# A change to a kernel

A Trainium2 kernel in raw Bass. Each change is traced through the code before it is run; then its result is given, and at the end why.

## The inputs

From the reference program:

~~~python
D_MODEL = 1024
BATCH = 1
SEQ = 512
DEPTH = 1
D_PLE = 256
HEAD_DIM = 64
ROPE_DIM = HEAD_DIM // 4
ROPE_THETA = 500000.0
N_HEADS_A = 8
N_HEADS_B = 8
WIDTH_A = N_HEADS_A * HEAD_DIM
WIDTH_B = N_HEADS_B * HEAD_DIM
N_IDX_HEADS = 8
IDX_DIM = 64
TOPK_MAX = 256
Q_BLOCK = 128
EPS = 1e-6
NEG = -1e30
SPLITS = (WIDTH_A, HEAD_DIM, HEAD_DIM, WIDTH_A,
          N_IDX_HEADS * IDX_DIM, IDX_DIM, N_IDX_HEADS,
          WIDTH_B, WIDTH_B, WIDTH_B, N_HEADS_B, WIDTH_B)
D_IN = sum(SPLITS)
DEPTH_2 = 2
GRID_W = 64
CTX_LEN = 256
D_MIX = D_MODEL
BRANCH_W = D_MIX // 2
A_HEADS = 8
A_QK = BRANCH_W // (2 * A_HEADS)
A_V = 2 * A_QK
CONV_W = 3
C_HEADS = 8
C_HEAD_DIM = BRANCH_W // C_HEADS
NA_KH = 8
NA_KW = 16
D_GROUPS = 8
D_GROUP_W = BRANCH_W // D_GROUPS
ROPE_BASE = 10000.0
N_EVEN = (DEPTH_2 + 1) // 2
N_ODD = DEPTH_2 // 2
EVEN_IN = 8 * BRANCH_W
ODD_IN = 6 * BRANCH_W
_drawn_inputs = setup_inputs
def setup_inputs(seed=0):
    out = dict(first_inputs(seed))
    for name, value in second_inputs(seed + 1).items():
        if name != "x":
            out[name + "_2"] = value
    return out
def setup_inputs(seed=0):
    import zlib
    import numpy as np
    out = dict(_drawn_inputs(seed))
    spreads = {}
    factors = {'g_post': 13.034,
     'g_ple': 17.108,
     'lam_a_2': 64.0,
     'subln_a_2': 34.301,
     'rpb_c_2': 38.17,
     'b_mod_2': 7.485,
     'norm_pre_2': 2.787,
     'norm_post_2': 3.896}
    for name, (base, spread) in spreads.items():
        noise = np.random.default_rng([zlib.crc32(name.encode()), seed]).standard_normal(out[name].shape)
        drawn = base * np.exp(spread * noise) if base else spread * noise
        out[name] = __import__('jax').numpy.asarray(drawn.astype(out[name].dtype))
    for name, factor in factors.items():
        out[name] = (out[name] * factor).astype(out[name].dtype)
    return out
~~~

## The kernel

This version passes the check below. Parts that the changes do not touch are left out, as marked.

~~~python
from contextlib import ExitStack
import numpy as np
import concourse.bass as bass
from concourse import mybir
F32 = mybir.dt.float32
F32R = mybir.dt.float32r
ALU = mybir.AluOpType
ACT = mybir.ActivationFunctionType
AX = mybir.AxisListType
P = 128
S = 512
L = 256
D = 1024
NK = D // P
ST = S // P
LT = L // P
HEADS = 8
TOPK = S // 4
EPS = 1e-6
NEG = -1e30
# ... lines 21 to 35 left out
GUEST = {host: mod for host, mod in zip(HOSTS, MODS)}
# ... lines 37 to 46 left out
COL = {}
# ... lines 48 to 55 left out
def constants():
    i = np.arange(P)
    ident = np.eye(P)
# ... lines 59 to 90 left out
def lay_out(a):
# ... lines 92 to 143 left out
    bias = np.full((HEADS, 2, 64, 14, 64), NEG, f)
# ... lines 145 to 158 left out
class Attention:
    def __init__(self, tiles, keys, maps, wide):
        self.tiles, self.keys, self.maps, self.wide = tiles, keys, maps, wide
        self.duos = [(pair, t) for pair in range(HEADS // 2) for t in range(tiles)]
        self.steps = 2 * len(self.duos)
    def tile(self, i):
        return self.duos[i // 2][1]
    def next_preps(self, i):
        pair, at = divmod(i, 2 * self.tiles)
        at -= 2 * self.tiles - 2 if self.maps == 2 else 2
        return (pair + 1, at) if at in (0, 1) and pair + 1 < HEADS // 2 else None
def build(nc, dram, out):
    with ExitStack() as ctx:
        def sb(name, shape, dt=F32):
            return ctx.enter_context(nc.sbuf_tensor(name, shape, dt))
        def sem(name):
            return ctx.enter_context(nc.semaphore(name))
        XH, XL = (sb(n, [P, NK, S], F32R) for n in ("x_high", "x_low"))
        CH, CL = (sb(n, [P, NK, L], F32R) for n in ("ctx_high", "ctx_low"))
        BH, BL = (sb(n, [P, 4, S], F32R) for n in ("b_high", "b_low"))
        KH, KL = (sb(n, [P, 4, S + L], F32R) for n in ("k_high", "k_low"))
        QM = sb("q_masked", [P, 4, 2, S], F32R)
        CT = sb("decay", [HEADS, 2, S], F32R)
        MASKR = sb("mask_r", [P, 2, P], F32R)
        WH, WL = (sb(n, [P, ROOM, 512], F32R) for n in ("w_high", "w_low"))
        RAW = sb("w_raw", [P, 2, 4, 512])
        MX = sb("mod_x", [P, NK, 4], F32R)
        SQC = sb("squares_sb", [P, len(SQ), P])
        TAB = sb("tables_sb", [P, 2, S])
        COLS = sb("cols_sb", [P, N_COLS])
        SEL = sb("sel_sb", [4, 2 + 2 * P])
        SM = sb("small", [P, 96])
        MC = sb("mod_cols", [P, 2, 16, 2])
        MROW, GROW = (sb(n, [4, 2, 512]) for n in ("mod_rows", "gate_rows"))
        LAM = sb("lam_sb", [P, 4 * 32])
        AR_COLS = 12352
        AR = sb("arena", [P, AR_COLS])
        CHA, CLA = (t[:, :, :].rearrange("p (a two) n -> p a (two n)", two=2) for t in (CH, CL))
        def arena(at, *shape):
            n = int(np.prod(shape))
            assert at + n <= AR_COLS, (at, shape)
            v = AR[:, at:at + n]
            if len(shape) == 2:
                v = v.rearrange("p (a b) -> p a b", a=shape[0])
            if len(shape) == 3:
                v = v.rearrange("p (a b c) -> p a b c", a=shape[0], b=shape[1])
            return v
        PS = ctx.enter_context(nc.psum_tensor("psum", [P, 8 * 512], F32))
        BANK = [PS[:, 512 * b:512 * b + 512] for b in range(8)]
        square = lambda name: SQC[:, SQ[name], :]
        col = lambda name, k=0: COLS[:, COL[name][0] + k:COL[name][0] + k + 1]
        ident = square("ident")
# ... lines 211 to 215 left out
        def sig(name):
            if name not in named:
                named[name] = sem(name)
            return named[name]
        def tile_in(t):
            return sig(f"x_in{t}" if t < ST else f"ctx_in{t - ST}")
        before, begun = {}, {}
        def stage(kind, name, n):
            if (kind, name) not in begun:
                begun[kind, name] = before.get(kind, 0)
# ... lines 226 to 231 stand in the diff
            eng.wait_ge(bank_full[b], n + 1)
            return BANK[b]
        def consumed(eng, key):
            b, n = fills[key]
            eng.wait_ge(bank_free[b], n + 1)
        def frees(ins, key):
            ins.then_inc(bank_free[fills[key][0]], 1)
        block = ctx.enter_context(nc.Block())
# ... lines 240 to 273 left out
        A_X = arena(0, ST, D)
# ... lines 275 to 280 left out
        A_WI = arena(7712, 4, 8)
        A_QI = arena(7744, 4, S)
        A_SCW = arena(7744, 3, S)
        A_SC = arena(9792, 3, S)
        A_R = arena(11328, 2, S)
        A_KF = arena(3328, 2, S)
# ... lines 287 to 296 left out
        M_MG = arena(0, 16, S)
        M_O = arena(0, ST, D)
        M_X = arena(4096, ST, D)
        M_PIN = arena(8192, ST, 256)
# ... lines 301 to 309 stand in the diff
        E_QCP = arena(2048, 2, S)
        E_V = arena(3072, LT + ST, 512)
        E_KF = arena(6144, 4, S)
        E_R = arena(8192, 2, S)
        E_P = arena(6144, 4, S + L)
        E_PT = arena(9216, 4, S + L)
# ... lines 316 to 318 left out
        E_Z, E_ZC = arena(3072, 4, S), arena(5120, 4, L)
        E_Y, E_YC = arena(6144, 4, S), arena(8192, 4, L)
        E_ZCP, E_YCP = arena(5120, 2, S), arena(8192, 2, S)
        pair = lambda t: t.rearrange("p (a n) -> p a n", a=2)
        E_ROW = arena(3072, 2, D)
        E_BROW, E_NROW = arena(9216, D), arena(10240, D)
        E_O = arena(6144, ST + LT, D)
        E_X = arena(0, 3, D)
# ... lines 327 to 336 left out
        N_ROW = arena(2048, D)
        N_BROW, N_NROW = arena(4096, D), arena(5120, D)
        N_O = arena(8192, ST, D)
        N_X = arena(3072, 3, D)
        gate_row = lambda layer, i: (MROW if layer else GROW)[:, i % 2, :]
        PAIR_BIAS = lambda h: N_B[:, h % 2, :]
# ... lines 343 to 345 left out
        def _(pe):
# ... lines 347 to 360 left out
            def next_bank(key):
                turn[0] += 1
                return open_bank(key, (turn[0] - 1) % 8)
            def fills_bank(mm, key):
                mm.then_inc(bank_full[fills[key][0]], 1)
            used, tied = [0], {}
            by_k = lambda hi, lo, n: [(hi[:, k, :], lo[:, k, :]) for k in range(n)]
            X, C, B, CA, MXS = (by_k(*p) for p in ((XH, XL, NK), (CH, CL, NK), (BH, BL, 4), (CHA, CLA, 4), (MX, MX, NK)))
            split = lambda name: lambda k: pe.wait_ge(sig(name), k + 1)
            turned = lambda name: lambda k: consumed(pe, (name, k))
            due = []
            def unit(chunk, k, x, c=None):
# ... lines 373 to 377 left out
                for i, (kind, j, a, b) in enumerate(spec):
                    key = (chunk, i)
                    acc = next_bank(key) if k == 0 else BANK[fills[key][0]]
                    hi, lo = (c if kind.endswith("c") else x)[k]
# ... lines 382 to 398 left out
                    for n, (l, r) in enumerate(passes):
                        mm = pe.matmul(o, l, r, start=(k == 0 and n == 0 and kind != "fc"),
# ... lines 401 to 403 left out
                if k < len(units) - 1:
                    used[0] += 1
                    mm.then_inc(w_used, 1)
# ... lines 407 to 410 left out
            def turn_due():
                while due:
                    layer, i = due.pop()
                    consumed(pe, (f"mod{layer}_{i}", 0))
                    acc = next_bank(("modT", layer, i))
                    for j in range(4):
                        mm = pe.matmul(acc[:, 2 * j:2 * j + 2], MROW[:, i % 2, P * j:P * j + P], SEL[:, 0:2],
                                       start=True, stop=True)
                    fills_bank(mm, ("modT", layer, i))
            def gemm(chunk, x, c=None, ready=None):
                n = len(UNITS[chunk])
                for k in range(n):
                    if ready:
                        ready(k)
                    unit(chunk, k, x, c)
                    if chunk in GUEST:
                        unit("mod%d_%d" % GUEST[chunk], k, MXS)
                    if k == min(3, n - 2):
                        turn_due()
                if chunk in GUEST and GUEST[chunk][1] < 4:
                    due.append(GUEST[chunk])
            def turns(name, tiles, src, n_k):
                for k in range(n_k):
                    acc = next_bank((name, k))
# ... lines 435 to 440 stand in the diff
                    acc = next_bank((name, i))
                    fills_bank(pe.matmul(acc[:, :], square(perm), q, start=True, stop=True), (name, i))
            def scores(key, bank, prep, t, kh, kl, extra=()):
                pe.wait_ge(sig("qm"), prep + 1)
                qh, ql = (QM[:, slot_of(prep), n, P * t:P * t + P] for n in range(2))
                n_keys = kh.shape[-1]
                acc = (open_bank if n_keys <= 512 else open_two)(key, bank)
                for c0 in range(0, n_keys, 512):
                    part = slice(c0, min(c0 + 512, n_keys))
                    passes = [(qh, kh[:, part], c0), (ql, kh[:, part], c0), (qh, kl[:, part], c0), *extra]
                    for n, (l, r, c) in enumerate(passes):
                        mm = pe.matmul(acc[:, c:c + r.shape[-1]], l, r, start=n == 0, stop=n == len(passes) - 1)
                fills_bank(mm, key)
                qm_last[prep] = key
            def attention(name, keys_of, v_of, p_of, pt_of, extra=lambda head, t, w: ()):
# ... lines 456 to 462 left out
                def turn(i):
# ... lines 464 to 467 left out
                    for c in range(0, n, 4):
                        key = (name, "T", i, c)
                        acc = open_bank(key, 4 + (i % 2 if a.wide <= 512 else c // 4))
                        for kt in range(c, min(n, c + 4)):
                            mm = pe.transpose(acc[:, P * (kt - c):P * (kt - c) + P],
                                              p_of(i)[:, P * kt:P * kt + P], ident)
                        fills_bank(mm, key)
                def values(i):
# ... lines 476 to 486 left out
                    acc = BANK[fills[key][0]]
                    for kt in range(*((0, middle) if half == 0 else (middle, n))):
                        for hh in range(2):
                            mm = pe.matmul(acc[64 * hh:64 * hh + 64, 0:P], v_of(2 * pr + hh, kt),
# ... lines 491 to 507 left out
                        values(i)
                        score(i + lead, 1)
                turn(a.steps - 1)
                for i in range(a.steps, a.steps + 3):
                    values(i)
            pe.wait_ge(sig("consts_in"), 16 * 5)
            pe.wait_ge(sig("xn"), ST)
            turns("xT", ST, A_X, NK)
            gemm("keys", X, ready=turned("xT"))
            gemm("qi", X)
            gemm("qa", X)
            rotate("rope_a", ROPE_A, "perm_a")
            pe.wait_ge(sig("ki_split"), 1)
            for h in range(HEADS):
                for t in range(1, ST):
# ... lines 523 to 525 left out
            gemm("qb", X)
            gemm("kb", X)
            gemm("vb", X)
# ... lines 529 to 537 left out
            def decay(head, t, w):
                one = MASKR[0:HEADS, 0, head:head + 1].broadcast_to((HEADS, P))
# ... lines 540 to 543 left out
            gemm("ga", X)
            gemm("gb", X)
            gemm("ma0", X)
            gemm("ma1", X)
            gemm("ba0", CA, ready=split("oa_lo"))
            gemm("ba1", CA)
            gemm("mb0", X)
            gemm("mb1", X)
            gemm("bb0", B, ready=split("ob_lo"))
            gemm("bb1", B)
            gemm("wo0", X, ready=split("mrg_lo"))
            gemm("wo1", X)
            pe.wait_ge(sig("p_in"), 16)
            turns("pT", ST, M_PIN, 2)
            gemm("ple0", B, ready=turned("pT"))
            gemm("ple1", B)
# ... lines 560 to 565 stand in the diff
                for i in (4, 5):
                    consumed(pe, (f"mod{layer}_{i}", 0))
                    for v in range(2 - layer):
                        key = ("modG", layer, i, v)
# ... lines 570 to 580 stand in the diff
            gemm("e_v", X, C)
            pe.wait_ge(sig("ke_lo"), 4)
            for j in range(2):
                consumed(pe, ("e_k", 4 + j))
            for i in range(ST + LT):
# ... lines 586 to 591 left out
            for i in range(6):
                pe.wait_ge(sig("sq"), i + 1)
                acc = next_bank(("ms", i))
                fills_bank(pe.matmul(acc[:, :], square("ones_blk"), E_SQ[:, i, :], start=True, stop=True),
                           ("ms", i))
            for chunk in ("e_ga", "cb", "ub", "bb", "gc"):
                gemm(chunk, X, C)
            gate_rows(0)
            mixed = [(BH[:, k, :], BL[:, k, :]) for k in range(4)] + X[4:]
# ... lines 601 to 612 stand in the diff
                consumed(pe, ("n_k", i))
            for i in range(ST + LT):
                consumed(pe, ("n_v", i))
            attention("n", keys, lambda head, kt: N_V[:, kt, 64 * head:64 * head + 64],
                      lambda i: N_P[:, i % 3, :], lambda d, hh, kt: N_PT[:, 2 * (d % 2) + hh, P * kt:P * kt + P])
            for chunk in ("gn", "ud", "gd"):
                gemm(chunk, X)
            gemm("dft0", B, ready=turned("ud"))
            gemm("dft1", B)
            for j in range(4):
                for i in range(2):
                    consumed(pe, (f"dft{i}", j))
                acc = next_bank(("fmix", j))
# ... lines 626 to 642 left out
        def _(sp):
            for t in range(ST):
                sp.dma_start(A_X[:, t, :], dram["x"][P * t:P * t + P, :]).then_inc(sig(f"x_in{t}"), 16)
            sp.dma_start(SQC[:, :, :], dram["squares"].rearrange("a p n -> p a n")).then_inc(sig("consts_in"), 16)
            sp.dma_start(COLS[:, :], dram["cols"]).then_inc(sig("consts_in"), 16)
            sp.dma_start(TAB[:, :, :], dram["tables"][0:2].rearrange("a p n -> p a n")).then_inc(sig("consts_in"), 16)
            sp.dma_start(SEL[:, :], dram["sel"]).then_inc(sig("consts_in"), 16)
            sp.dma_start(LAM[:, :], dram["lam"].broadcast_to((P, P))).then_inc(sig("consts_in"), 16)
            for g in range(N_GRANULES):
# ... lines 652 to 654 left out
                sp.dma_start(RAW[:, g % 2, :, :].rearrange("p a n -> p (a n)"),
                             dram["stream"][g]).then_inc(raw_in[g % 2], 16)
        SSQ, NEGMAX, ROWSUM, RINV, TOP8 = 0, 16, 24, 32, 40
        scr = lambda c, n=1: SM[:, c:c + n]
        @block.scalar
        def _(act):
            at = [0]
            def high(upto):
                while at[0] <= min(upto, N_UNITS - 1):
# ... lines 664 to 668 left out
                    act.copy(WH[:, u % ROOM, :], RAW[:, (u // 4) % 2, u % 4, :]).then_inc(w_hi, 1)
                    at[0] += 1
            def ahead(chunk):
                high(UNITS[chunk][-1] + ROOM - 1)
            def link(ins):
                n = act_step[0] = act_step[0] + 1
# ... lines 675 to 687 stand in the diff
                   .then_inc(root_made, 1)
            def guest_rows(host):
                layer, i = GUEST[host]
                key = (f"mod{layer}_{i}", 0)
                ps = filled(act, key)
                if (layer, i) in ((0, 4), (0, 5)):
# ... lines 694 to 701 left out
            def prep(name, head, m, q, mask, width=S):
# ... lines 703 to 705 left out
                act.activation(QM[:, slot_of(p), 0, 0:width], q, ACT.Copy, scale=mask).then_inc(sig("qm_hi"), 1)
# ... lines 707 to 711 left out
            for n in range(2):
                act.copy(MASKR[:, n, :], SQC[:, n, :]).then_inc(sig("mask_r"), 1)
            high(2)
            for k in range(NK):
                ps = filled(act, ("xT", k))
                act.activation(XH[:, k, :], ps[:, :], ACT.Copy, scale=col("g_pre", k)).then_inc(sig("xT_hi"), 1)
# ... lines 718 to 724 left out
            act.activation(W1, W1, ACT.Exp, scale=-1.0).then_inc(sig("f_exp"), 1)
# ... lines 726 to 728 left out
            act.copy(CT[:, 0, :], A_F[0:HEADS, 1, :]).then_inc(sig("ct_hi"), 1)
# ... lines 730 to 734 left out
            for i in range(2):
                act.wait_ge(sig("rope_a_out"), i + 1)
                act.copy(BH[:, i, :], A_KF[:, i, :]).then_inc(sig("ki_hi"), 1)
# ... lines 738 to 755 left out
            for j in range(4):
                ps = filled(act, ("kb", j))
                act.copy(KH[:, j, 0:S], ps[:, :]).then_inc(sig("kb_hi"), 1)
# ... lines 759 to 823 left out
            for c, name, hi in (("ga", "oa", CHA), ("gb", "ob", BH)):
# ... lines 825 to 831 left out
                for j in range(4):
                    act.wait_ge(sig(f"{name}_g"), j + 1)
                    q = A_QA if c == "ga" else A_QB
                    act.copy(hi[:, j, :], q[:, j, :]).then_inc(sig(f"{name}_hi"), 1)
            act.wait_ge(sig("ob_lo"), 4)
            for half, name in enumerate(("ma", "mb")):
# ... lines 838 to 844 left out
                for c in range(2):
                    ahead(f"{('ba', 'bb')[half]}{c}")
                    if half:
                        for j in range(4 * c, 4 * c + 4):
                            act.wait_ge(sig("mrg"), j + 1)
                            act.copy(XH[:, j, :], M_MG[:, 8 + j, :]).then_inc(sig("mrg_hi"), 1)
            act.wait_ge(sig("mrg_lo"), 8)
            for t in range(ST):
                act.dma_start(M_X[:, t, :], dram["x"][P * t:P * t + P, :]).then_inc(sig(f"x_in{t}"), 16)
            act.dma_start(M_PIN[:, :, :], dram["p"].rearrange("(t p) n -> p t n", p=P)).then_inc(sig("p_in"), 16)
            for r, v in enumerate((M_GPOST, M_GPLE)):
                act.dma_start(v, dram["rows"][r:r + 1, :].broadcast_to((P, D))).then_inc(sig("norm_rows_in"), 16)
            ahead("wo0")
            for t in range(ST):
                ps = filled(act, ("wo0", t))
                frees(act.copy(M_O[:, t, 0:512], ps[:, :]), ("wo0", t))
# ... lines 861 to 864 left out
                consumed(act, ("wo0", t))
                consumed(act, ("wo1", t))
            rms("o", ST, lambda t: M_O[:, t, :], o_ready, M_JUNK)
            for k in range(2):
# ... lines 869 to 874 stand in the diff
                    ps = filled(act, (f"ple{c}", t))
                    frees(act.copy(M_O[:, t, 512 * c:512 * c + 512], ps[:, :]), (f"ple{c}", t))
# ... lines 877 to 883 stand in the diff
                    ps = filled(act, (f"pg{c}", t))
                    if i >= 2:
                        act.wait_ge(sig("ge"), i - 1)
# ... lines 887 to 906 stand in the diff
                ps = filled(act, ("e_q", i))
                q = E_QT[:, i, :] if i < 4 else E_QCP[:, i - 4, :]
                frees(act.activation(q, ps[:, :], ACT.Copy, scale=32 ** -0.5), ("e_q", i))
            ahead("e_k")
            for i in range(6):
                ps = filled(act, ("e_k", i))
                if i < 4:
                    frees(act.copy(E_KF[:, i, :], ps[:, :]), ("e_k", i))
                else:
                    p = 2 * (i - 4)
                    act.copy(KH[:, p:p + 2, 0:L], pair(ps)).then_inc(sig("kc_hi"), 1)
# ... lines 918 to 921 left out
            for j in range(4):
                act.wait_ge(sig("rope_e_out"), 5 + j)
                act.copy(KH[:, j, L:L + S], E_KF[:, j, :]).then_inc(sig("ke_hi"), 1)
            def exps_two(name):
                def f(i, t, m):
# ... lines 927 to 931 left out
                    frees(act.activation(E_P[:, 2 * (i % 2) + m, 0:w], PS[:, 512 * b:512 * b + w], ACT.Exp,
                                         bias=scr(NEGMAX + c), accum_out=scr(ROWSUM + c)), key)
# ... lines 934 to 957 left out
            def high_mixed(gated, x_tiles, c_pairs):
                for p in range(2):
                    act.wait_ge(sig(gated), 5 + p)
                    for hi, q in (x_tiles[2 * p], x_tiles[2 * p + 1], c_pairs[p]):
                        act.copy(hi, q).then_inc(sig("mix_hi"), 1)
# ... lines 963 to 975 left out
            act.dma_start(E_BROW, dram["rows"][4:5, :].broadcast_to((P, D))).then_inc(sig("gate_rows0_in"), 16)
            act.dma_start(E_NROW, dram["rows"][2:3, :].broadcast_to((P, D))).then_inc(sig("gate_rows0_in"), 16)
            act.wait_ge(sig("x2_out"), 16 * ST)
            for t in range(3):
                src = dram["x2"][P * t:P * t + P, :]
                act.dma_start(E_X[:, t, :], src).then_inc(tile_in(t), 16)
            act.wait_ge(sig("row0"), 4)
            ahead("eo0")
            for c in range(2):
                if c:
                    ahead("eo1")
                for t in range(ST + LT - 2 * c):
                    ps = filled(act, (f"eo{c}", t))
                    frees(act.copy(E_O[:, t, 512 * c:512 * c + 512], ps[:, :]), (f"eo{c}", t))
            def e_ready(t):
# ... lines 991 to 1014 stand in the diff
                p = 2 * (i - 4)
                hi, k = (KH[:, i, 0:S], ps) if i < 4 else (KH[:, p:p + 2, S:S + L], pair(ps))
                act.copy(hi, k).then_inc(sig("nk_hi"), 1)
            ahead("n_v")
            for t in range(ST):
                ps = filled(act, ("n_v", t))
                frees(act.copy(N_V[:, t, :], ps[:, :]), ("n_v", t))
            def exps_n(i, t, m):
# ... lines 1023 to 1030 left out
                if t == ST - 1 and i // (2 * ST) + 1 < HEADS // 2:
                    h = 2 * (i // (2 * ST)) + hh
                    act.dma_start(PAIR_BIAS(h), dram["bias"][h + 2]).then_inc(sig(f"bias_in{hh}"), 16)
# ... lines 1034 to 1039 left out
            for j in range(4):
                act.wait_ge(sig("gn_g"), j + 1)
                act.copy(KH[:, j, 0:S], N_QT[:, j, :]).then_inc(sig("nix_hi"), 1)
            ahead("ud")
            for t in range(ST):
                ps = filled(act, ("ud", t))
                act.copy(BH[:, t, :], ps[:, :]).then_inc(sig("ud_hi"), 1)
# ... lines 1047 to 1056 left out
            for j in range(4):
                consumed(act, ("fmix", j))
                act.copy(XH[:, 4 + j, :], N_Y[:, j, :]).then_inc(sig("nix_hi"), 1)
            act.wait_ge(sig("nix_lo"), 8)
            act.dma_start(N_BROW, dram["rows"][5:6, :].broadcast_to((P, D))).then_inc(sig("gate_rows1_in"), 16)
            act.dma_start(N_NROW, dram["rows"][3:4, :].broadcast_to((P, D))).then_inc(sig("gate_rows1_in"), 16)
            act.wait_ge(sig("row1"), 2)
            for t in range(3):
                act.dma_start(N_X[:, t, :], dram["x3"][P * t:P * t + P, :]).then_inc(sig(f"x_in{t}"), 16)
            act.dma_start(N_QT[:, 0:2, :].rearrange("p a n -> p (a n)"), dram["x3"][P * 3:P * 4, :]).then_inc(sig("x_in3"), 16)
# ... lines 1067 to 1074 left out
            rms("oo", ST, lambda t: N_O[:, t, :], n_ready, M_JUNK)
            for t in range(ST):
                act.wait_ge(sig("x4"), t + 1)
                act.dma_start(out[P * t:P * t + P, :], N_O[:, t, :]).then_inc(sig("stored"), 16)
            act.wait_ge(sig("stored"), 16 * ST)
        @block.vector
        def _(dve):
            dve_step = [0]
            def link(ins):
# ... lines 1084 to 1093 stand in the diff
                qm = QM[:, slot_of(p), :, 0:width]
                dve.scalar_tensor_tensor(qm[:, 1, :], q, mask, qm[:, 0, :].bitcast(F32), ALU.mult,
                                         ALU.subtract).then_inc(sig("qm"), 1)
            def low(out, x, hi, hi_name, n):
                dve.wait_ge(sig(hi_name), n)
                return dve.tensor_tensor(out, x, hi.bitcast(F32), ALU.subtract)
            rms("x", ST)
            for t in range(ST):
                dve.wait_ge(sig(f"x_in{t}"), 16)
                dve.tensor_scalar(A_X[:, t, :], A_X[:, t, :], scr(SSQ + t), None, ALU.mult).then_inc(sig("xn"), 1)
# ... lines 1104 to 1120 left out
            dve.tensor_scalar(W1, W1, 1.0, None, ALU.add).then_inc(sig("f_one"), 1)
# ... lines 1122 to 1128 left out
            def rope(name, i, q, r, width=S):
# ... lines 1130 to 1133 left out
                dve.tensor_tensor(q, r[:, 0, :], r[:, 1, :], ALU.add).then_inc(sig(f"{name}_out"), 1)
            for i, (q, src) in enumerate(ROPE_A):
# ... lines 1136 to 1139 left out
                if i == 1:
                    for n in range(2):
                        dve.wait_ge(sig("rope_a_out"), n + 1)
                        ins = low(BL[:, n, :], A_KF[:, n, :], BH[:, n, :], "ki_hi", n + 1)
                        if n == 0:
                            link(ins)
                        else:
                            ins.then_inc(sig("ki_split"), 1)
# ... lines 1148 to 1151 left out
            for h in range(HEADS):
                if h + 1 < HEADS:
                    prep_i(h + 1)
                for t in range(1, ST):
                    i, w = 3 * h + t - 1, P * (t + 1)
                    consumed(dve, ("i", i))
                    r, acc = A_R[:, i % 2, 0:w], A_SC[:, t - 1, 0:w]
                    if h == 0:
                        ins = dve.tensor_scalar(acc, r, A_WI[:, t, h:h + 1], None, ALU.mult)
                    else:
                        dve.wait_ge(sig("idx_sum"), i - 2)
                        ins = dve.scalar_tensor_tensor(acc, r, A_WI[:, t, h:h + 1], acc, ALU.mult, ALU.add)
                    ins.then_inc(sig("idx_sum"), 1)
            def topk(t):
# ... lines 1166 to 1168 left out
                src = sc
                for _ in range(TOPK // 8):
                    link(dve.max(best, src))
                    link(dve.match_replace(work, best, src, TAKEN))
                    src = work
# ... lines 1174 to 1246 left out
            dve.tensor_reduce(scr(80, 2), lam4[:, :, 0, :], AX.X, ALU.add).then_inc(sig("lam_dot"), 1)
# ... lines 1248 to 1251 left out
            def modulation(layer, parts, rows=None):
                for i in parts:
# ... lines 1254 to 1259 left out
                    else:
                        row, brow, nrow = rows
                        for v in range(2 - layer):
# ... lines 1263 to 1267 left out
                            dve.tensor_tensor(row(v)[:, part], row(v)[:, part], nrow[:, part], ALU.mult)\
                               .then_inc(sig(f"row{layer}"), 1)
# ... lines 1270 to 1277 left out
            for c, name, q, hi, lo in (("ga", "oa", A_QA, CHA, CLA), ("gb", "ob", A_QB, BH, BL)):
# ... lines 1279 to 1285 left out
                for j in range(4):
                    dve.wait_ge(sig(f"{name}_g"), j + 1)
                    low(lo[:, j, :], q[:, j, :], hi[:, j, :], f"{name}_hi", j + 1).then_inc(sig(f"{name}_lo"), 1)
            modulation(0, (0, 1, 2))
            for half, name in enumerate(("ba", "bb")):
                for j in range(8):
# ... lines 1292 to 1298 left out
                    if half:
                        consumed(dve, key)
                        dve.tensor_tensor(g, g, M_MG[:, j, :], ALU.add).then_inc(sig("mrg"), 1)
                        dve.wait_ge(sig("mrg"), j + 1)
                        low(XL[:, j, :], g, XH[:, j, :], "mrg_hi", j + 1).then_inc(sig("mrg_lo"), 1)
            modulation(1, (0,))
# ... lines 1305 to 1318 stand in the diff
            modulation(1, (1,))
# ... lines 1320 to 1327 stand in the diff
                    consumed(dve, (f"pg{c}", t))
# ... lines 1329 to 1361 stand in the diff
                frees(low(KL[:, p, 0:L], pair(ps), KH[:, p, 0:L], "kc_hi", i + 1), ("e_k", 4 + i))
            dve.wait_ge(sig("tab_e_in"), 16)
            for i, (q, src) in enumerate(ROPE_E):
                consumed(dve, src)
# ... lines 1366 to 1368 left out
            for j in range(4):
                dve.wait_ge(sig("rope_e_out"), 5 + j)
                low(KL[:, j, L:L + S], E_KF[:, j, :], KH[:, j, L:L + S], "ke_hi", j + 1).then_inc(sig("ke_lo"), 1)
# ... lines 1372 to 1421 left out
            def low_mixed(x_tiles, c_pairs, before):
                for p in range(2):
                    for n, (hi, lo, q) in enumerate((x_tiles[2 * p], x_tiles[2 * p + 1], c_pairs[p])):
                        low(lo, q, hi, "mix_hi", before + 3 * p + n + 1).then_inc(sig("mix_lo"), 1)
# ... lines 1426 to 1449 left out
            low_mixed([(XH[:, 4 + j, :], XL[:, 4 + j, :], E_Y[:, j, :]) for j in range(4)],
                      [(CH[:, 4 + 2 * p:6 + 2 * p, :], CL[:, 4 + 2 * p:6 + 2 * p, :], pair(E_YCP[:, p, :])) for p in range(2)], 6)
            dve.wait_ge(sig("mix_lo"), 12)
            dve.wait_ge(sig("gate_rows0_in"), 32)
            modulation(0, (4, 5), (lambda v: E_ROW[:, v, :], E_BROW, E_NROW))
# ... lines 1455 to 1478 stand in the diff
                part = (slice(None), i, slice(0, S)) if i < 4 else (slice(None), p, slice(S, S + L))
                frees(low(KL[part], ps if i < 4 else pair(ps), KH[part], "nk_hi", i + 1), ("n_k", i))
            for t in range(LT):
                ps = filled(dve, ("n_v", ST + t))
                frees(dve.tensor_copy(N_V[:, ST + t, :], ps[:, :]), ("n_v", ST + t))
            def max_n(i, t, m):
# ... lines 1485 to 1487 left out
                b = fills[key][0]
# ... lines 1489 to 1491 left out
                bias = PAIR_BIAS(hh)[:, 64 * (6 - 2 * t):64 * (14 - 2 * t)]
# ... lines 1493 to 1508 left out
            for j in range(4):
                low(KL[:, j, 0:S], N_QT[:, j, :], KH[:, j, 0:S], "nix_hi", j + 1).then_inc(sig("nix_lo"), 1)
# ... lines 1511 to 1521 left out
            for j in range(4):
                consumed(dve, ("fmix", j))
                low(XL[:, 4 + j, :], N_Y[:, j, :], XH[:, 4 + j, :], "nix_hi", 5 + j).then_inc(sig("nix_lo"), 1)
            dve.wait_ge(sig("gate_rows1_in"), 32)
            modulation(1, (4, 5), (lambda v: N_ROW, N_BROW, N_NROW))
# ... lines 1527 to 1540 stand in the diff
    from concourse.bass_utils import run_bass_kernel_spmd
    nc = bacc.Bacc("TRN2", target_bir_lowering=False, num_devices=1)
    arrays = lay_out(inputs)
    dram = {n: nc.dram_tensor(n, arrays[n].shape, F32, kind="ExternalInput").ap() for n in INPUTS}
    for n in ("x2", "x3"):
        dram[n] = nc.dram_tensor(n + "_kept", (S, D), F32, kind="Internal").ap()
    out = nc.dram_tensor("out", (S, D), F32, kind="ExternalOutput").ap()
    build(nc, dram, out)
    r = run_bass_kernel_spmd(nc, [{n: arrays[n] for n in INPUTS}], core_ids=[0])
    return r.results[0]["out"].reshape(1, S, D)
~~~

## The check

Each version is built for the chip and then run in the instruction-level simulator with its race detector on. The run must end, and the outputs must be finite and agree with the reference within bounds. A version can fail by a data race, a semaphore race, a deadlock, NaN or inf, wrong values, a read of memory that it has not written, or a refusal by the build. The simulator fills memory that was never written with NaN and refuses most reads of bytes that still belong to an earlier tile. The race detector takes semaphore waits and drains, with what follows from them, as order. Queue order serves between TensorE's matmuls and transposes, except in the row-tile case below; on another engine it does not order a compute instruction's write after an earlier compute instruction's read, whatever the distance. It also counts as data races, when nothing orders them, two engines on one PSUM bank and 32-partition quadrant, reads included; two matmuls from different row tiles of one tiling mode into one bank and quadrant; and two Pool instructions in which different Q7 cores both read or both write the same 16 partitions, the cores being counted from each operand's start partition. A wait on an engine's compute instruction covers its earlier compute instructions. Most reads of SBUF or PSUM bytes last written under another tensor's name are refused, padding included.

## Change 1, to the kernel above

~~~diff
--- before.py
+++ after.py
@@ -226,6 +226,7 @@
                 before[kind] = begun[kind, name] + n
             return sig(kind), begun[kind, name]
         fills, count, turn = {}, [0] * 8, [0]
+        globals()["FILLS"] = fills
         unit_done = {}
         def filled(eng, key):
             b, n = fills[key]
@@ -301,9 +302,10 @@
         M_TMP = arena(8192, 2, S)
         M_GPOST = arena(9216 + 1024, D)
         M_GPLE = arena(10240 + 1024, D)
-        M_JUNK = TAB[:, :, :].rearrange("p a n -> p (a n)")
+        M_JUNK = QM[:, 0, :, :].rearrange("p a n -> p (a n)")
+        G_TC = TAB[:, :, :]
         G_XN = arena(0, ST, D)
-        G_CX = arena(10240, LT, D)
+        G_CX = arena(9216, LT, D)
         G_T = arena(8192, 4, S)
         E_QT = arena(0, 4, S)
         E_QC = arena(2048, 4, L)
@@ -435,6 +437,14 @@
                     for t in range(tiles):
                         mm = pe.transpose(acc[:, P * t:P * t + P], src[:, t, P * k:P * k + P], ident)
                     fills_bank(mm, (name, k))
+            def turn_pairs(name, src):
+                for p in range(NK // 2):
+                    acc = next_bank((name, p))
+                    for k in range(2):
+                        for t in range(LT):
+                            c = L * k + P * t
+                            mm = pe.transpose(acc[:, c:c + P], src[:, t, P * (2 * p + k):P * (2 * p + k) + P], ident)
+                    fills_bank(mm, (name, p))
             def rotate(name, tiles, perm):
                 for i, (q, src) in enumerate(tiles):
                     consumed(pe, src)
@@ -560,6 +570,8 @@
             pe.wait_ge(sig("x1"), ST)
             turns("x1T", ST, M_X, NK)
             gemm("pg0", X, ready=turned("x1T"))
+            pe.wait_ge(sig("cn"), LT)
+            turn_pairs("cT", G_CX)
             gemm("pg1", X)
             turn_due()
             def gate_rows(layer):
@@ -570,11 +582,9 @@
                         acc = next_bank(key)
                         fills_bank(pe.matmul(acc[:, :], SEL[:, 2 + P * v:2 + P * v + P], gate_row(layer, i),
                                              start=True, stop=True), key)
-            pe.wait_ge(sig("cn"), LT)
-            turns("cT", LT, G_CX, NK)
             pe.wait_ge(sig("x2n"), ST)
             turns("x2T", ST, G_XN, NK)
-            pe.wait_ge(sig("cT_lo"), NK)
+            pe.wait_ge(sig("cT_lo"), NK // 2)
             gemm("e_q", X, C, ready=split("x2T_lo"))
             gemm("e_k", X, C)
             rotate("rope_e", ROPE_E, "perm_e")
@@ -601,12 +611,12 @@
             mixed_c = [(KH[:, k, 0:L], KL[:, k, 0:L]) for k in range(4)] + C[4:]
             gemm("eo0", mixed, mixed_c, ready=lambda k: pe.wait_ge(sig("mix_lo"), 3 * (k // 2) + 3))
             gemm("eo1", mixed, mixed_c)
-            pe.wait_ge(sig("c3n"), LT)
-            turns("c3T", LT, E_O[:, ST:, :], NK)
             pe.wait_ge(sig("x3n"), ST)
             turns("x3T", ST, G_XN, NK)
-            pe.wait_ge(sig("c3T_lo"), NK)
             gemm("n_q", X, ready=split("x3T_lo"))
+            pe.wait_ge(sig("c3n"), LT)
+            turn_pairs("c3T", E_O[:, ST:, :])
+            pe.wait_ge(sig("c3T_lo"), NK // 2)
             gemm("n_k", X, C)
             gemm("n_v", X, C)
             for i in range(6):
@@ -675,13 +685,20 @@
                 ins.then_inc(sig("act_step"), 1)
                 act.wait_ge(sig("act_step"), n)
             act_step = [0]
-            def rms(name, n, src, ready, junk, c=SSQ, width=D):
+            def rms(name, n, src, ready, junk, c=SSQ, width=D, each=False):
                 squares_summed, b = stage("squares_summed", name, n)
                 for t in range(n):
                     ready(t)
                     if b + t:
                         act.wait_ge(squares_summed, b + t)
                     act.activation(junk, src(t), ACT.Square, accum_out=scr(c + t)).then_inc(squares_summed, 1)
+                    if each:
+                        root_made, r = stage("root_made", name, n)
+                        act.wait_ge(squares_summed, b + t + 1)
+                        act.activation(scr(c + t), scr(c + t), ACT.Sqrt, bias=col("eps"), scale=1.0 / width)\
+                           .then_inc(root_made, 1)
+                if each:
+                    return
                 act.wait_ge(squares_summed, b + n)
                 root_made, b = stage("root_made", name, 1)
                 act.activation(scr(c, n), scr(c, n), ACT.Sqrt, bias=col("eps"), scale=1.0 / width)\
@@ -869,6 +886,8 @@
                 ps = filled(act, ("pT", k))
                 act.copy(BH[:, k, :], ps[:, :]).then_inc(sig("pT_hi"), 1)
             act.wait_ge(sig("x1"), ST)
+            for t in range(LT):
+                act.dma_start(G_CX[:, t, :], dram["ctx"][P * t:P * t + P, :]).then_inc(sig(f"ctx_in{t}"), 16)
             for c in range(2):
                 ahead(f"ple{c}")
                 for t in range(ST):
@@ -877,7 +896,14 @@
             for k in range(NK):
                 ps = filled(act, ("x1T", k))
                 act.copy(XH[:, k, :], ps[:, :]).then_inc(sig("x1T_hi"), 1)
+            rms("cx", LT, lambda t: G_CX[:, t, :], lambda t: act.wait_ge(sig(f"ctx_in{t}"), 16), M_JUNK, c=8)
+            def affine_pairs(name):
+                for p in range(NK // 2):
+                    consumed(act, (name, p))
+                    act.copy(CH[:, 2 * p:2 * p + 2, :], pair(G_TC[:, p % 2, :])).then_inc(sig(f"{name}_hi"), 1)
             for c in range(2):
+                if c:
+                    affine_pairs("cT")
                 ahead(f"pg{c}")
                 for t in range(ST):
                     i = 4 * c + t
@@ -887,20 +913,15 @@
                     frees(act.activation(M_TMP[:, i % 2, :], ps[:, :], ACT.Sigmoid), (f"pg{c}", t))
                 guest_rows(f"pg{c}")
             rms("e", ST, lambda t: M_O[:, t, :], lambda t: act.wait_ge(sig("ge"), 5 + t), M_JUNK)
-            act.wait_ge(sig("x2"), ST)
+            def affine_split(name):
+                for k in range(NK):
+                    consumed(act, (name, k))
+                    act.copy(XH[:, k, :], G_T[:, k % 4, :]).then_inc(sig(f"{name}_hi"), 1)
+            rms("x2", ST, lambda t: M_X[:, t, :], lambda t: act.wait_ge(sig("x2"), t + 1), M_JUNK, each=True)
             for t in range(ST):
                 act.dma_start(dram["x2"][P * t:P * t + P, :], M_X[:, t, :]).then_inc(sig("x2_out"), 16)
-            for t in range(LT):
-                act.dma_start(G_CX[:, t, :], dram["ctx"][P * t:P * t + P, :]).then_inc(sig(f"ctx_in{t}"), 16)
-            def affine_split(name, n_k, hi):
-                for k in range(n_k):
-                    consumed(act, (name, k))
-                    act.copy(hi[:, k, :], G_T[:, k % 4, 0:hi.shape[-1]]).then_inc(sig(f"{name}_hi"), 1)
-            rms("x2", ST, lambda t: M_X[:, t, :], lambda t: None, M_JUNK)
-            rms("cx", LT, lambda t: G_CX[:, t, :], lambda t: act.wait_ge(sig(f"ctx_in{t}"), 16), M_JUNK, c=8)
             act.dma_start(TAB[:, :, :], dram["tables"][2:4].rearrange("a p n -> p a n")).then_inc(sig("tab_e_in"), 16)
-            affine_split("cT", NK, CH)
-            affine_split("x2T", NK, XH)
+            affine_split("x2T")
             act.wait_ge(sig("x2_out"), 16 * ST)
             ahead("e_q")
             for i in range(6):
@@ -991,24 +1012,24 @@
                 consumed(act, ("eo0", t))
                 consumed(act, ("eo1", t))
             rms("eo", ST + LT, lambda t: E_O[:, t, :], e_ready, M_JUNK, c=0)
-            for t in range(3, ST + LT):
-                act.wait_ge(sig("x3"), t - 2)
-                src = dram["x2"][P * t:P * t + P, :] if t < ST else dram["ctx"][P * (t - ST):P * (t - ST) + P, :]
-                act.dma_start(E_X[:, t % 3, :], src).then_inc(tile_in(t), 16)
-            act.wait_ge(sig("x3"), ST)
+            def x3_ready(t):
+                act.wait_ge(sig("x3"), t + 1)
+                n = t + 3
+                if n < ST + LT:
+                    src = dram["x2"][P * n:P * n + P, :] if n < ST else dram["ctx"][P * (n - ST):P * (n - ST) + P, :]
+                    act.dma_start(E_X[:, n % 3, :], src).then_inc(tile_in(n), 16)
+            rms("x3", ST + LT, lambda t: E_O[:, t, :], x3_ready, M_JUNK, c=0, each=True)
             for t in range(ST):
                 act.dma_start(dram["x3"][P * t:P * t + P, :], E_O[:, t, :]).then_inc(sig("x3_out"), 16)
-            act.wait_ge(sig("x3"), ST + LT)
-            rms("x3", ST + LT, lambda t: E_O[:, t, :], lambda t: None, M_JUNK, c=0)
             act.wait_ge(sig("x3_out"), 16 * ST)
-            affine_split("c3T", NK, CH)
-            affine_split("x3T", NK, XH)
+            affine_split("x3T")
             for h in range(2):
                 act.dma_start(PAIR_BIAS(h), dram["bias"][h]).then_inc(sig(f"bias_in{h}"), 16)
             ahead("n_q")
             for i in range(4):
                 ps = filled(act, ("n_q", i))
                 frees(act.activation(N_QT[:, i, :], ps[:, :], ACT.Copy, scale=0.125), ("n_q", i))
+            affine_pairs("c3T")
             ahead("n_k")
             for i in range(6):
                 ps = filled(act, ("n_k", i))
@@ -1084,10 +1105,25 @@
                 dve_step[0] += 1
                 ins.then_inc(sig("dve_step"), 1)
                 dve.wait_ge(sig("dve_step"), dve_step[0])
+            def root_of(name, n, t, c=SSQ):
+                root_made, b = stage("root_made", name, n)
+                dve.wait_ge(root_made, b + t + 1)
+                link(dve.reciprocal(scr(c + t), scr(c + t)))
             def rms(name, n, c=SSQ, width=D):
                 root_made, b = stage("root_made", name, 1)
                 dve.wait_ge(root_made, b + 1)
                 link(dve.reciprocal(scr(c, n), scr(c, n)))
+            weighed = [0]
+            def weigh(name, n, tile, gain):
+                squares_summed, b = stage("squares_summed", name, n)
+                for t in range(n):
+                    dve.wait_ge(squares_summed, b + t + 1)
+                    dve.tensor_tensor(tile(t), tile(t), gain(t), ALU.mult).then_inc(sig("weighed"), 1)
+                weighed[0] += n
+            def add_normed(t, o, x, out, name, c=SSQ):
+                if t == 0:
+                    dve.wait_ge(sig("weighed"), weighed[0])
+                dve.scalar_tensor_tensor(out, o, scr(c + t), x, ALU.mult, ALU.add).then_inc(sig(name), 1)
             def prep(name, head, m, q, mask, width=S):
                 p = prep_of(name, head, m)
                 dve.wait_ge(sig("qm_hi"), p + 1)
@@ -1305,14 +1341,12 @@
             for t in range(ST):
                 ps = filled(dve, ("wo1", t))
                 frees(dve.tensor_copy(M_O[:, t, 512:1024], ps[:, :]), ("wo1", t))
+            dve.wait_ge(sig("norm_rows_in"), 32)
+            weigh("o", ST, lambda t: M_O[:, t, :], lambda t: M_GPOST)
             rms("o", ST)
-            dve.wait_ge(sig("norm_rows_in"), 32)
-            def add_normed(t, o, x, g, name, c=SSQ):
-                link(dve.scalar_tensor_tensor(o, o, scr(c + t), g, ALU.mult, ALU.mult))
-                dve.tensor_tensor(x, x, o, ALU.add).then_inc(sig(name), 1)
             for t in range(ST):
                 dve.wait_ge(sig(f"x_in{t}"), 32)
-                add_normed(t, M_O[:, t, :], M_X[:, t, :], M_GPOST, "x1")
+                add_normed(t, M_O[:, t, :], M_X[:, t, :], M_X[:, t, :], "x1")
             for k in range(2):
                 ps = filled(dve, ("pT", k))
                 frees(low(BL[:, k, :], ps[:, :], BH[:, k, :], "pT_hi", k + 1), ("pT", k))
@@ -1320,8 +1354,29 @@
             for k in range(NK):
                 ps = filled(dve, ("x1T", k))
                 frees(low(XL[:, k, :], ps[:, :], XH[:, k, :], "x1T_hi", k + 1), ("x1T", k))
+            rms("cx", LT, c=8)
+            for t in range(LT):
+                dve.tensor_scalar(G_CX[:, t, :], G_CX[:, t, :], scr(8 + t), None, ALU.mult).then_inc(sig("cn"), 1)
+            def affine_pairs(name, layer):
+                def low_part(p):
+                    t = slice(2 * p, 2 * p + 2)
+                    low(CL[:, t, :], pair(G_TC[:, p % 2, :]), CH[:, t, :], f"{name}_hi", p + 1)\
+                        .then_inc(sig(f"{name}_lo"), 1)
+                for p in range(NK // 2):
+                    ps = filled(dve, (name, p))
+                    if p >= 2:
+                        dve.wait_ge(sig(f"{name}_lo"), p - 1)
+                    for n in range(2):
+                        k, c = 2 * p + n, slice(L * n, L * n + L)
+                        ins = dve.tensor_scalar(G_TC[:, p % 2, c], ps[:, c], MC[:, layer, 8 + k, 1:2],
+                                                MC[:, layer, k, 1:2], ALU.mult, ALU.add)
+                    frees(ins, (name, p))
+                    if p:
+                        low_part(p - 1)
+                low_part(NK // 2 - 1)
             for c in range(2):
                 if c:
+                    affine_pairs("cT", 0)
                     modulation(1, (2,))
                 for t in range(ST):
                     consumed(dve, (f"ple{c}", t))
@@ -1329,33 +1384,33 @@
                     e = M_O[:, t, 512 * c:512 * c + 512]
                     dve.tensor_tensor(e, e, M_TMP[:, t % 2, :], ALU.mult).then_inc(sig("ge"), 1)
             modulation(1, (3,))
+            weigh("e", ST, lambda t: M_O[:, t, :], lambda t: M_GPLE)
             rms("e", ST)
-            dve.wait_ge(sig("norm_rows_in"), 32)
-            for t in range(ST):
-                add_normed(t, M_O[:, t, :], M_X[:, t, :], M_GPLE, "x2")
-            def affine_split(name, layer, v, n_k, hi, lo):
-                w = hi.shape[-1]
+            def normed_out(name, n, tiles, n_x, signal, place, c=SSQ):
+                def one(t):
+                    root_of(name, n, t, c)
+                    dve.tensor_scalar(place(t), tiles(t), scr(c + t), None, ALU.mult)\
+                       .then_inc(sig(signal if t < n_x else "c3n"), 1)
+                return one
+            x2_normed = normed_out("x2", ST, lambda t: M_X[:, t, :], ST, "x2n", lambda t: G_XN[:, t, :])
+            for t in range(ST):
+                add_normed(t, M_O[:, t, :], M_X[:, t, :], M_X[:, t, :], "x2")
+                if t:
+                    x2_normed(t - 1)
+            x2_normed(ST - 1)
+            def affine_split(name, layer):
                 def low_part(k):
-                    low(lo[:, k, :], G_T[:, k % 4, 0:w], hi[:, k, :], f"{name}_hi", k + 1)\
-                        .then_inc(sig(f"{name}_lo"), 1)
-                for k in range(n_k):
+                    low(XL[:, k, :], G_T[:, k % 4, :], XH[:, k, :], f"{name}_hi", k + 1).then_inc(sig(f"{name}_lo"), 1)
+                for k in range(NK):
                     ps = filled(dve, (name, k))
                     if k >= 4:
                         dve.wait_ge(sig(f"{name}_lo"), k - 3)
-                    frees(dve.tensor_scalar(G_T[:, k % 4, 0:w], ps[:, 0:w], MC[:, layer, 8 + k, v:v + 1], MC[:, layer, k, v:v + 1],
+                    frees(dve.tensor_scalar(G_T[:, k % 4, :], ps[:, :], MC[:, layer, 8 + k, 0:1], MC[:, layer, k, 0:1],
                                             ALU.mult, ALU.add), (name, k))
                     if k:
                         low_part(k - 1)
-                low_part(n_k - 1)
-            rms("x2", ST)
-            for t in range(ST):
-                dve.tensor_scalar(G_XN[:, t, :], M_X[:, t, :], scr(SSQ + t), None, ALU.mult).then_inc(sig("x2n"), 1)
-            rms("cx", LT, c=8)
-            for t in range(LT):
-                dve.tensor_scalar(G_CX[:, t, :], G_CX[:, t, :], scr(8 + t), None, ALU.mult).then_inc(sig("cn"), 1)
-            affine_split("cT", 0, 1, NK, CH, CL)
-            dve.wait_ge(sig("cT_lo"), NK)
-            affine_split("x2T", 0, 0, NK, XH, XL)
+                low_part(NK - 1)
+            affine_split("x2T", 0)
             for i in range(2):
                 ps = filled(dve, ("e_k", 4 + i))
                 p = slice(2 * i, 2 * i + 2)
@@ -1455,24 +1510,20 @@
             for t in range(ST + LT - 2, ST + LT):
                 ps = filled(dve, ("eo1", t))
                 frees(dve.tensor_copy(E_O[:, t, 512:1024], ps[:, :]), ("eo1", t))
+            dve.wait_ge(sig("row0"), 4)
+            weigh("eo", ST + LT, lambda t: E_O[:, t, :], lambda t: E_ROW[:, t // ST, :])
             rms("eo", ST + LT, c=0)
-            dve.wait_ge(sig("row0"), 4)
+            x3_normed = normed_out("x3", ST + LT, lambda t: E_O[:, t, :], ST, "x3n",
+                                   lambda t: G_XN[:, t, :] if t < ST else E_O[:, t, :], c=0)
             for t in range(ST + LT):
-                o = E_O[:, t, :]
                 dve.wait_ge(tile_in(t), 48 if t < ST else 32)
-                link(dve.scalar_tensor_tensor(o, o, scr(t), E_ROW[:, t // ST, :], ALU.mult, ALU.mult))
-                dve.tensor_tensor(o, o, E_X[:, t % 3, :], ALU.add).then_inc(sig("x3"), 1)
-            rms("x3", ST + LT, c=0)
-            dve.wait_ge(sig("x3"), ST + LT)
-            for t in range(ST):
-                dve.tensor_scalar(G_XN[:, t, :], E_O[:, t, :], scr(t), None, ALU.mult).then_inc(sig("x3n"), 1)
-            for t in range(LT):
-                o = E_O[:, ST + t, :]
-                dve.tensor_scalar(o, o, scr(ST + t), None, ALU.mult).then_inc(sig("c3n"), 1)
+                add_normed(t, E_O[:, t, :], E_X[:, t % 3, :], E_O[:, t, :], "x3")
+                if t:
+                    x3_normed(t - 1)
+            x3_normed(ST + LT - 1)
             dve.wait_ge(sig("x3_out"), 16 * ST)
-            affine_split("c3T", 1, 1, NK, CH, CL)
-            dve.wait_ge(sig("c3T_lo"), NK)
-            affine_split("x3T", 1, 0, NK, XH, XL)
+            affine_split("x3T", 1)
+            affine_pairs("c3T", 1)
             for i in range(6):
                 ps = filled(dve, ("n_k", i))
                 p = slice(2 * (i - 4), 2 * (i - 4) + 2)
@@ -1527,14 +1578,13 @@
             for t in range(ST):
                 ps = filled(dve, ("oo1", t))
                 frees(dve.tensor_copy(N_O[:, t, 512:1024], ps[:, :]), ("oo1", t))
+            dve.wait_ge(sig("row1"), 2)
+            weigh("oo", ST, lambda t: N_O[:, t, :], lambda t: N_ROW)
             rms("oo", ST)
-            dve.wait_ge(sig("row1"), 2)
-            for t in range(ST):
-                o = N_O[:, t, :]
+            for t in range(ST):
                 x = N_X[:, t, :] if t < 3 else N_QT[:, 0:2, :].rearrange("p a n -> p (a n)")
                 dve.wait_ge(sig(f"x_in{t}"), 64)
-                link(dve.scalar_tensor_tensor(o, o, scr(t), N_ROW, ALU.mult, ALU.mult))
-                dve.tensor_tensor(o, o, x, ALU.add).then_inc(sig("x4"), 1)
+                add_normed(t, N_O[:, t, :], x, N_O[:, t, :], "x4")
 INPUTS = ("stream", "x", "ctx", "p", "cols", "rows", "squares", "tables", "sel", "lam", "bias")
 def kernel(**inputs):
     import concourse.bacc as bacc
~~~

### Trace

1. Hunks in diff order.
 - `globals()["FILLS"]`: a Python name only.
 - Arena: `M_JUNK` moves from TAB to QM slot 0, `G_TC` is TAB, `G_CX` moves from 10240 to 9216.
 - PE: `turn_pairs` added. cT moves between pg0 and pg1, c3T after n_q, and the `_lo` waits drop to NK//2.
 - ACT `rms(each=True)`: one root per tile.
 - ACT: ctx DMAs after x1, `rms("cx")` and `affine_pairs("cT")` earlier, x2 and x3 rms per tile, `x3_ready` issues the E_X refills, c3T after n_q.
 - DVE: `root_of`, `weigh`, `add_normed` with an output operand, `affine_pairs`, `normed_out`, interleaved x2 and x3 loops, x4 through `weigh`.

2. `M_JUNK = QM[:, 0, :, :]` spans 2*512 = 1024 columns, as wide as a row tile. Could PE still be reading QM slot 0? ACT reaches `rms("o")` after `filled(act, ("wo0", t))`, and PE's i, a and b scores precede wo0 in its queue; the d and dc scores precede eo0 and the n scores oo0, whose banks ACT waits for before `rms("eo")` and `rms("oo")`. Successive junk writes are separated by `act.wait_ge(squares_summed, b + t)`. Closed.

3. `G_CX` covers 9216..11264. M_GPOST is 10240..11264, M_GPLE 11264..12288, M_TMP 8192..9216. The ctx DMA for t=1 overwrites M_GPOST, whose last read is `weigh("o")`. ACT issues it after `act.wait_ge(sig("x1"), ST)`, and x1 comes after weigh on DVE. M_GPLE is untouched. G_T (8192..10240) overlaps G_CX tile 0 later, but DVE writes G_T only after `filled(dve, (name, p))` for all four cT pairs, so PE has read G_CX. Closed.

4. `affine_pairs`, p=0..3. p=0 writes TAB slot 0, p=1 slot 1 and then low(0). p=2 waits cT_lo >= 1, which follows low(0), which itself waited cT_hi >= 1. p=3 waits 2, and after it low(3) brings cT_lo to 4 = NK//2. Each pair fills one bank with 512 columns and frees it once, on the second tensor_scalar. The later tables DMA into TAB follows ACT's x2 waits, and x2 comes after DVE's lows and, through cT_hi, after ACT's copies. Closed.

5. Can the new PE order deadlock? cT needs cn. DVE gives cn after the x1T lows and the cx root. ACT makes that root before `ahead("pg0")`, needing only the ctx DMAs. pg1 may need cT's banks, which DVE frees without pg1. For c3T, DVE finishes x3T and starts c3T without waiting for n_q, while ACT evacuates n_q first. No cycle appears in the printed lines. N_B's address is left out, so its DMA against the delayed c3T read is not judged.

6. `weigh("e")` multiplies M_O in place after `squares_summed` b+t+1, so ACT's Square has read the tile. The cumulative `weighed` waits are 4, 8, 14, 18, matching 4+4+6+4 tiles. The operands are SBUF and the scalar is a [P,1] column. Closed.

7. The x2 loop. Column scr(t) holds e's root until add_normed(t). ACT's new accumulation into scr(t) waits `sig("x2"), t + 1`, so only a consumed column is rewritten. `x2_normed(t-1)` writes G_XN tile t-1 = arena 1024(t-1).., the same bytes as M_O tile t-1. Was M_O tile t-1 still to be read? Its reader was add_normed(t-1). `root_of` waits ACT's root, made after x2 >= t. For t=1: bytes 0..1023 in columns, read by add_normed(0), then x2=1, Square, Sqrt, wait, write. Ordered. The final x2_normed(3) follows the same chain.

8. The x3 loop uses the same helper, but its neighbours differ. `E_X = arena(0, 3, D)` has slots 0..1023, 1024..2047, 2048..3071. `G_XN = arena(0, ST, D)` starts at the same column, so G_XN tile t is E_X slot t for t = 0, 1, 2. The place lambda is `G_XN[:, t, :] if t < ST`. Is E_X dead when G_XN is written? Run it:
 - DVE t=0: `dve.wait_ge(tile_in(0), 48)`, add_normed(0) reads E_X slot 0, x3=1.
 - ACT `x3_ready(0)`: x3 >= 1, n = 3 < 6, `act.dma_start(E_X[:, n % 3, :], src)` writes x2 tile 3 into slot 0 and will raise tile_in(3). Then ACT squares tile 0 and makes root 0, with no wait on that DMA.
 - DVE t=1: add_normed(1) reads slot 1, then `x3_normed(0)`: root_of waits root_made b+1, the reciprocal is linked, and the tensor_scalar writes G_XN tile 0, columns 0..1023.
 The DMA and the tensor_scalar both write columns 0..1023. DVE's first wait for that DMA is `dve.wait_ge(tile_in(3), 48)` at t=3, two iterations later. The root only proves that the DMA was issued; by the Trainium skill's DMA page, data has landed only once the full completion increment has arrived. Nothing orders the two writes.

9. Remaining trips. t=2: x3_normed(1) writes columns 1024..2047 against the refill n=4 (ctx tile 0). t=3: add_normed(3) reads slot 0, expecting x2 tile 3. If the DMA landed first, the slot holds normalized tile 0 instead. If it landed later, G_XN tile 0 is lost before `turns("x3T", ST, G_XN, NK)`. x3_normed(2) then meets the refill n=5 in slot 2. Either landing order gives wrong data too. Could another wait cover it? The old code issued x3n only after all x3 adds; that removed gap was what kept E_X and G_XN apart. G_XN tile 3 (3072..4095) only lies over E_ROW row 0, whose reads in `weigh` are past after the `weighed` wait.

10. The x3T G_T writes over E_O tiles 2 and 3 wait `x3_out` 16*ST and the x3T fills. The x4 path adds in place in N_O from N_X at 3072..6144 for t < 3 and from `N_QT[:, 0:2, :]` for t = 3, both disjoint from N_O at 8192. Both close.

11. Weighing: the one fault found is DVE's x3_normed write into G_XN tile 0 against ACT's refill DMA of E_X slot 0, unordered on every schedule and repeated for slots 1 and 2. Wrong values would also follow, but the detector meets the unordered pair of writes first. The forecast is a data race.

Verdict before the run: it fails with a data race (chance of passing: 3 in 100).

### Result

The version failed with a data race.

~~~text
RaceCondition: Single-core race (core 0)
WRITE(arena) without proper synchronization with prior op WRITE(arena) that updates x_in3 to 48, but this WRITE only waited on x_in3 >= 32. The prior op is SDMA packets on HWDGE queue of Activation (qActDynamicHW) engines 0,1,2,3,4,5,6,7,8,9,10,11,12,13,14,15 (#19 on engine 0).
Prior Instruction I-13055 : ACT DMACopy wait:S[x3]>=1 out=[dt.float32@arena_set:[[12352, 128], [1, 1024]]] in=[dt.float32@x2_kept_set+393216:[[1024, 128], [1, 1024]]] queue=qActDynamicHW mode=Copy oob_is_err=True cce_op=AluOpType.bypass single_packet=False ant_dge_precooked=True  update:S[x_in3]+=16
Current Instruction I-16161 : DVE TensorScalarPtr wait:S[dve_step]>=335 out=[dt.float32@arena_set:[[12352, 128], [1, 1024]]] in=[dt.float32@arena_set+6144:[[12352, 128], [1, 1024]], dt.float32@small_set:[[96, 128], [1, 1]]] op0=AluOpType.mult reverse0=False op1=AluOpType.bypass reverse1=False apply_transpose=False is_tensor_scalar_addr=False is_scalar_tensor_tensor=False is_tensor_tensor_scan=False negate_second_output=False  update:S[x3n]++1
~~~

## Trying a fix

Step 8 found this fault. The prior I-13055 is `x3_ready(0)`'s ACT refill of E_X slot 0, which brings x_in3 to 48. The current I-16161 is `x3_normed(0)` on DVE, with only x_in3 >= 32 awaited. Each normalised write must follow the add that consumes its slot's refill.

~~~diff
--- before.py
+++ after.py
@@ -1519,7 +1519,8 @@
                 dve.wait_ge(tile_in(t), 48 if t < ST else 32)
                 add_normed(t, E_O[:, t, :], E_X[:, t % 3, :], E_O[:, t, :], "x3")
-                if t:
-                    x3_normed(t - 1)
-            x3_normed(ST + LT - 1)
+                if t >= 3:
+                    x3_normed(t - 3)
+            for t in range(ST + LT - 3, ST + LT):
+                x3_normed(t)
             dve.wait_ge(sig("x3_out"), 16 * ST)
             affine_split("x3T", 1)
~~~

With a lag of three, slots 0, 1 and 2 are overwritten after adds 3, 4 and 5 have waited for their refills. The linked reciprocal also covers each add's read. Signal counts stay unchanged, and ACT never waits for x3n or c3n inside this loop, so no cycle arises. The main risk is a hidden fault after the loop: N_B's address is left out, and its DMA now precedes the c3T reads. Chance of passing: 72 in 100.

The patched version passed the check.

The pass confirms that a lag of three closes slots 0 to 2 for the checker; the patched version was not run on a chip. It cures the fault and keeps the per-tile roots, but the first normalised write moves from t=1 to t=3, and three of the six now follow the loop. E_ROW's columns, dead after `weigh`, could have held two tiles; G_XN tile 3 already lies over the first of them. "its DMA now precedes the c3T reads" is too strong: no printed line orders the two.

## Why change 1 failed

The deciding rule comes from the message and the Trainium skill's DMA page: only the full completion increment means landed data. Before the change, all x3 adds with their `tile_in` waits, and `dve.wait_ge(sig("x3"), ST + LT)`, came before the first G_XN write. A chip would be harmed too: whichever write lands last destroys the other's tile (not run).

The trace in hindsight. The forecast of a data race was right, and step 8 decided it.

Step 9's further pairs, refill n=4 in slot 1 and n=5 in slot 2, agree with the code but are not named in the message. The lag in the patched version closes them as well.

Step 5 left the placement of N_B against the delayed c3T read open, because its line is left out. The patched version keeps the order of that code, and the checker raised nothing there. Step 5 is also wrong that DVE starts c3T without waiting for n_q: DVE first waits in `filled` for the c3T transposes, which stand behind `gemm("n_q", ...)` in PE's queue. This makes no cycle, since n_q needs nothing from DVE's c3T work. The deadlock, `weigh` and `G_CX` doubts are likewise settled for the checker only.

To carry over. When a change interleaves a write with a loop that still refills a rotating buffer by DMA, compare the arena columns of the output tiles with the refill slots. For each overlap, find the wait on that DMA's full count that comes before the write, directly or through a chain of waits, and the read of the refilled data too, since a wait on later compute work of the issuing engine does not show that the data landed.
